# A change to a kernel

A Trainium2 kernel in Tile for eight cores. Each change is traced through the code before it is run; then its result is given, and at the end why.

## The inputs

From the reference program:

~~~python
D_MODEL = 1024
BATCH = 1
SEQ = 4096
DEPTH = 1
CTX_LEN = 256
GRID_W = 64
D_HYENA = D_MODEL // 2
D_RNN = D_MODEL // 2
D_MIX = D_HYENA + D_RNN
RNN_HEADS = 8
RNN_BLOCK = D_RNN // RNN_HEADS
D_IN = 4 * D_HYENA + 2 * D_RNN
HYENA_SHORT = 3
RNN_CONV = 4
FILTER_EMB = 33
FILTER_BANDS = (FILTER_EMB - 1) // 2
FILTER_HIDDEN = 64
FILTER_TARGET = 1e-2
FAST_DECAY = 0.3
SLOW_DECAY = 1.5
RG_C = 8.0
EPS = 1e-6
kernel_name = "hyena_rglru_hybrid_dit_block"
~~~

The reference program's inputs, by name, type and shape, before any split over the cores:

~~~text
x: bfloat16 [1, 4096, 1024]
c: bfloat16 [1, 1024]
ctx: bfloat16 [1, 256, 1024]
c_ctx: bfloat16 [1024]
w_mod: bfloat16 [1, 1024, 3072]
b_mod: bfloat16 [1, 3072]
norm_g: bfloat16 [1, 1024]
w_in: bfloat16 [1, 1024, 3072]
hy_conv_w: bfloat16 [1, 3, 1536]
hy_conv_b: bfloat16 [1, 1536]
f_w1: bfloat16 [1, 33, 64]
f_b1: bfloat16 [1, 64]
f_w2: bfloat16 [1, 64, 64]
f_b2: bfloat16 [1, 64]
f_w3: bfloat16 [1, 64, 64]
f_b3: bfloat16 [1, 64]
f_w4: bfloat16 [1, 64, 1024]
f_freq: bfloat16 [1, 3, 64]
hy_bias: bfloat16 [1, 512]
rg_conv_w: bfloat16 [1, 4, 512]
rg_conv_b: bfloat16 [1, 512]
rg_wa: bfloat16 [1, 2, 8, 64, 64]
rg_ba: bfloat16 [1, 2, 512]
rg_wx: bfloat16 [1, 2, 8, 64, 64]
rg_bx: bfloat16 [1, 2, 512]
rg_lam: bfloat16 [1, 2, 512]
br_norm_h: bfloat16 [1, 512]
br_norm_r: bfloat16 [1, 512]
w_out: bfloat16 [1, 1024, 1024]
final_g: bfloat16 [1024]
~~~

## The kernel

This version passes the check below. Parts that the changes do not touch are left out, as marked.

~~~python
import math
import ml_dtypes
import numpy as np
from concourse import bass, mybir
from concourse.libnrt import (
    TRN2_NUM_CORES_PER_NODE,
    PhysicalAddress,
    get_dma_mask_from_physical,
    logical_to_physical_core_id,
)
from concourse.kernels.custom_comms.operand import DstId, remote_transfer
A = mybir.ActivationFunctionType
OP = mybir.AluOpType
BF = mybir.dt.bfloat16
# ... lines 15 to 17 left out
GROUPS = [list(range(8))]
# ... lines 19 to 31 left out
def fourier_constants():
# ... lines 33 to 49 left out
    gl = np.concatenate(
# ... lines 51 to 70 left out
    return dft1, gl, inv1, m
def filter_constants():
# ... lines 73 to 81 left out
    zt = z.T.reshape(33, 64, 8, 8).transpose(2, 0, 3, 1).reshape(8, 33, 512)
# ... lines 83 to 86 left out
def position_constants():
# ... lines 88 to 92 left out
    for r in range(8):
        for j, tok in enumerate((r * 512 - 2, r * 512 - 1, r * 512 + 512)):
            if 0 <= tok < 4096:
                halo[r, j, :512] = emb[tok // 64]
                halo[r, j, 512:] = emb[tok % 64]
# ... lines 98 to 101 left out
def kernel(tc, ins, outs):
    nc = tc.nc
    out = outs[0]
    V, S, P, T, D = nc.vector, nc.scalar, nc.gpsimd, nc.tensor, nc.sync
    def const(arr, name, dt=NP_BF):
        return nc.inline_tensor(np.ascontiguousarray(arr.astype(dt)), name=name)
    dft1, gl, inv1, mfin = fourier_constants()
# ... lines 109 to 111 left out
    d_gl = const(gl, "k_gl")
# ... lines 113 to 117 left out
    d_col = const(colemb, "k_col")
# ... lines 119 to 121 left out
    d_sel = const(sel, "k_sel")
    d_id = const(np.eye(128), "k_id")
    from contextlib import ExitStack
    with ExitStack() as es:
        sb = es.enter_context(tc.sbuf_pool(name="sb", bufs=1))
        tp = es.enter_context(tc.sbuf_pool(name="tp", bufs=2))
        pp = es.enter_context(tc.psum_pool(name="pp", bufs=2))
        pw = es.enter_context(tc.psum_pool(name="pw", bufs=4))
        def st(shape, dt, name, tag=None):
            return sb.tile(shape, dt, name=name, tag=tag or name)
        def wps(shape=(128, 512), dt=F32, name="wps"):
            return pw.tile(list(shape), dt, name=name, tag="w")
        def pps(shape=(128, 1024), dt=F32, name="pps"):
            return pp.tile(list(shape), dt, name=name, tag="p")
        E = mybir.EngineType
        man = tc.manual_schedule(engines={E.PE, E.Activation, E.DVE, E.Pool, E.SP})
        man.__enter__()
        moda = st([128, 8, 6], F32, "moda")
        mod_cc = tc.collective(replica_groups=GROUPS, shared_outs=[moda[:]], sems=1)
        cc = mod_cc.__enter__()
        ident = st([128, 128], BF, "ident")
        cc2 = st([16, 128], BF, "cc2")
        cna = st([11, 128], BF, "cna")
        cnr = st([3, 128], BF, "cnr")
        x_sb = st([128, 4, 1024], BF, "x_sb")
        row8 = tp.tile([8, 512], BF, name="row8", tag="qt", bufs=4)
        sel8 = tp.tile([8, 4, 128], BF, name="sel8", tag="qt", bufs=4)
        pos_c = st([128, 512], BF, "pos_c")
# ... lines 150 to 162 stand in the diff
        mask = st([128, 8, 3], F32, "mask")
        lrow = ((pid + 7) % 8) * 512 + 510
        rrow = ((pid + 1) % 8) * 512
# ... lines 166 to 172 stand in the diff
        D.dma_start(out=mask[:], in_=d_mask[bass.ds(pid, 1), :, :].rearrange("o p (k j) -> (o p) k j", j=3))
        w_in = ins["w_in"][0].rearrange("(k p) n -> p k n", p=128)
        wg = {}
        def load_group(name, col, tag):
            wg[name] = st([128, 8, 512], BF, "wg_" + name, tag=tag)
            for h in range(4):
                D.dma_start(out=wg[name][:, 2 * h : 2 * h + 2, :], in_=w_in[:, 2 * h : 2 * h + 2, col : col + 512])
        load_group("xr", 2048, "wga")
        cf = st([6, 64], BF, "cf")
        w1b = st([33, 64], BF, "w1b")
        w23b = st([64, 2, 64], BF, "w23b")
        zt_sb = st([33, 512], F32, "zt_sb")
        cnb = st([5, 128], BF, "cnb")
        par = st([20, 512], BF, "par")
        wab = st([128, 2, 128], BF, "wab")
        w4 = st([64, 2, 64], BF, "w4")
        pid_p = P.partition_id()
        P.dma_start(out=w1b[:], in_=ins["f_w1"][0])
        P.dma_start(out=zt_sb[:], in_=d_zt[bass.ds(pid_p, 1), :, :].rearrange("o j t -> (o j) t"))
        P.dma_start(out=cf[3:6, :], in_=ins["f_freq"][0])
        for j, nm in enumerate(("f_b1", "f_b2", "f_b3")):
            P.dma_start(out=cf[j : j + 1, :], in_=ins[nm][0:1, :])
        D.dma_start(out=par[0:9, :], in_=ins["hy_conv_w"][0].rearrange("k (g c) -> (k g) c", c=512))
        D.dma_start(out=par[9:12, :], in_=ins["hy_conv_b"][0].rearrange("(g c) -> g c", c=512))
        D.dma_start(out=par[12:16, :], in_=ins["rg_conv_w"][0])
        D.dma_start(out=par[16:17, :], in_=ins["rg_conv_b"][0:1])
        D.dma_start(out=par[17:18, :], in_=ins["hy_bias"][0:1])
        D.dma_start(out=par[18:19, :], in_=ins["br_norm_h"][0:1])
        D.dma_start(out=par[19:20, :], in_=ins["br_norm_r"][0:1])
        load_group("zr", 2560, "wgd")
        for h in range(2):
            D.dma_start(out=cnb[0:4, h * 64 : (h + 1) * 64], in_=ins["rg_conv_w"][0, :, bass.ds(pid * 64, 64)])
            D.dma_start(out=cnb[4:5, h * 64 : (h + 1) * 64], in_=ins["rg_conv_b"][0:1, bass.ds(pid * 64, 64)])
        ctx_sb = tp.tile([128, 2, 1024], BF, name="ctx_sb", tag="posr", bufs=1)
        wctx = st([128, 8, 2, 64], BF, "wctx", tag="wctx")
        for i in range(2):
            D.dma_start(out=ctx_sb[:, i, :], in_=ins["ctx"][0, i * 128 : (i + 1) * 128, :])
        for h in range(2):
            D.dma_start(out=wctx[:, :, h, :], in_=w_in[:, :, bass.ds(pid * 64 + 2048, 64)])
        V.memset(wab[:], 0.0)
        for j, nm in enumerate(("rg_wa", "rg_wx")):
            for d in range(2):
                D.dma_start(out=wab[d * 64 : (d + 1) * 64, j, d * 64 : (d + 1) * 64], in_=ins[nm][0, d, 0])
        load_group("v", 1024, "wgb")
        load_group("x1", 512, "wgc")
        D.dma_start(
            out=w4[:], in_=ins["f_w4"][0].rearrange("j (d c) -> j d c", d=2)[:, :, bass.ds(pid * 64, 64)]
        )
        win = st([128, 64, 64], BF, "win", tag="kf0")
        for h in range(4):
            D.dma_start(
# ... lines 224 to 226 left out
        inv_sb = st([128, 3, 64], BF, "inv_sb")
        D.dma_start(out=dft_sb[:], in_=d_dft1[:, :, :])
        D.dma_start(out=inv_sb[:], in_=d_inv1[:, :, :])
        load_group("x0", 0, "wga")
        load_group("zh", 1536, "wgd")
        gl_sb = st([128, 64, 128], BF, "gl_sb", tag="gl")
        for h in range(8):
            D.dma_start(out=gl_sb[:, h * 8 : h * 8 + 8, :], in_=d_gl[:, h * 8 : h * 8 + 8, :])
        fgb = st([128, 1024], BF, "fgb", tag="ph")
        D.dma_start(out=fgb[:], in_=ins["final_g"][:].unsqueeze(0).broadcast_to([128, 1024]))
        epst = st([128, 5], F32, "epst")
        V.memset(epst[:, 0:1], EPS)
        V.memset(epst[:, 1:2], math.exp(-1.0))
        V.memset(epst[:, 2:4], -0.5)
        V.memset(epst[:, 4:5], 0.25)
        ones = st([128, 1], BF, "ones")
        V.memset(ones[:], 1.0)
        onesb = st([128, 128], BF, "onesb")
        V.memset(onesb[:], 1.0)
        onesf = st([128, 1], F32, "onesf")
        V.memset(onesf[:], 1.0)
        def rsqrt(dst, mean):
            n, w = dst.shape[0], dst.shape[1]
            tmp = tp.tile([128, 2], F32, name="rs_tmp", tag="rs_tmp")
            V.tensor_scalar(out=tmp[0:n, 0:w], in0=mean, scalar1=EPS, scalar2=None, op0=OP.add)
            P.tensor_tensor(out=dst, in0=tmp[0:n, 0:w], in1=epst[0:n, 2 : 2 + w], op=OP.pow)
        cnp = wps([128, 16], BF, "cnp")
        T.transpose(cnp[:], cc2[:], ident[0:16, 0:16])
        sc = st([128, 8, 2], BF, "sc")
        S.activation(sc[:].rearrange("p k v -> p v k"), cnp[:].rearrange("p (v k) -> p v k", v=2), A.Silu)
        xl = x_sb
        xn = [tp.tile([128, 1024], BF, name="xn", tag="xn", bufs=4) for _ in range(4)]
        junk = st([128, 1024], BF, "junk0", tag="junk")
        sst = st([128, 8], F32, "sst")
        rst = st([128, 8], F32, "rst")
        def x_sum(i):
            V.tensor_tensor(out=xl[:, i, 0:512], in0=pos_ps[i][:], in1=x_sb[:, i, 0:512], op=OP.add)
            (P if i < 2 else V).tensor_tensor(out=xl[:, i, 512:1024], in0=x_sb[:, i, 512:1024], in1=pos_c[:], op=OP.add)
            S.activation(junk[:], xl[:, i, :], A.Square, scale=1.0 / 32, accum_out=sst[:, i : i + 1])
        def x_norm(i):
            V.tensor_scalar(out=xn[i][:], in0=xl[:, i, :], scalar1=rst[:, i : i + 1], scalar2=None, op0=OP.mult)
        w1f = st([33, 64], F32, "w1f")
        w23f = st([64, 2, 64], F32, "w23f")
        cfs = st([64, 6], F32, "cfs")
        fq = st([64, 3], F32, "fq")
        def mlp_prep():
            cfp = wps([64, 16], BF, "cfp")
            T.transpose(cfp[:, 0:6], cf[:], ident[0:6, 0:6])
            V.tensor_copy(cfs[:], cfp[:, 0:6])
            V.tensor_scalar(out=fq[:], in0=cfs[:, 3:6], scalar1=1.0 / (2 * math.pi), scalar2=None, op0=OP.mult)
        mlp = [zt_sb, None, None]
        mlp_ps = {}
        def mlp_mm(lay):
            lhs = w1f[:] if lay == 0 else w23f[:, lay - 1, :]
            mlp_ps[lay] = wps([64, 512], F32, "fps")
            T.matmul(mlp_ps[lay][:], lhsT=lhs, rhs=mlp[lay][:], start=True, stop=True)
        fus = {}
        def mlp_red(lay):
            fu = fus[lay] = tp.tile([64, 512], F32, name="fu", tag="sqt", bufs=4)
            fn = tp.tile([64, 512], F32, name="fn", tag="sqt", bufs=4)
            V.tensor_scalar(out=fu[:], in0=mlp_ps[lay][:], scalar1=cfs[:, lay : lay + 1], scalar2=fq[:, lay : lay + 1], op0=OP.add, op1=OP.mult)
            V.tensor_scalar(out=fn[:], in0=fu[:], scalar1=MAGIC, scalar2=MAGIC, op0=OP.add, op1=OP.subtract)
            V.tensor_tensor(out=fu[:], in0=fu[:], in1=fn[:], op=OP.subtract)
        def mlp_sin(lay):
            if lay < 2:
                mlp[lay + 1] = tp.tile([64, 512], F32, name="hcur", tag="qt", bufs=4)
                S.activation(mlp[lay + 1][:], fus[lay][:], A.Sin, scale=6.283185)
            else:
                mlp.append(st([64, 512], BF, "hl", tag="par"))
                S.activation(mlp[3][:], fus[lay][:], A.Sin, scale=6.283185)
        xt = [pps([128, 4, 512], BF, f"xt{g}") for g in range(2)]
        def x_transpose(i):
            for k in range(8):
                T.transpose(
                    xt[k // 4][:, k % 4, i * 128 : (i + 1) * 128], xn[i][:, k * 128 : (k + 1) * 128], ident[:]
                )
        pos_ps = []
        for i in range(4):
            pos_ps.append(wps(name="pos_ps"))
            T.matmul(pos_ps[i][:], lhsT=sel8[:, i, :], rhs=row8[:], start=True, stop=True)
        def h_sum():
            V.tensor_tensor(out=xh[:], in0=xh[:], in1=ph[:], op=OP.add)
            S.activation(junk[0:3], xh[:], A.Square, scale=1.0 / 32, accum_out=sst[0:3, 4:5])
        mps = wps([128, 3, 2], F32, "mps")
        for j in range(3):
            for k in range(8):
                T.matmul(mps[:, j, :], lhsT=wm[:, k, j * 128 : (j + 1) * 128], rhs=sc[:, k, :], start=k == 0, stop=k == 7)
# ... lines 314 to 323 stand in the diff
        for v in range(2):
            V.tensor_tensor(out=modl[:, :, v], in0=mps[:, :, v], in1=cn[:, 8:11], op=OP.add)
# ... lines 326 to 335 stand in the diff
        x_norm(2)
        x_norm(3)
        x_transpose(2)
        x_transpose(3)
        rsqrt(rst[0:3, 4:5], sst[0:3, 4:5])
        V.tensor_scalar(out=xh[:], in0=xh[:], scalar1=rst[0:3, 4:5], scalar2=None, op0=OP.mult)
        xth = wps([128, 8, 4], BF, "xth")
        for k in range(8):
            T.transpose(xth[:, k, 0:3], xh[:, k * 128 : (k + 1) * 128], ident[0:3, 0:3])
        mlp_mm(0)
        cc.wait_inc(cc.sems[0], n, acquire=[moda[:]])
        mod_cc.__exit__(None, None, None)
        mod = moda[:].rearrange("p r (j v) -> p (r j) v", v=2)
        modf = moda[:].rearrange("p r f -> p (r f)")
        gsc = st([128, 2, 8], F32, "gsc")
        for v in range(2):
            V.scalar_tensor_tensor(
                out=gsc[:, v, :], in0=mod[:, 8:16, v], scalar=1.0, in1=cn[:, 0:8], op0=OP.add, op1=OP.mult
# ... lines 354 to 357 left out
        def xm_half(g):
            cols = slice(g * 256, g * 256 + 256)
            dcol = slice(g * 256 + 2, g * 256 + 258)
            for k in range(8):
                src = xt[k // 4][:, k % 4, cols]
                if k < 4:
                    V.tensor_scalar(
                        out=xm[:, k, dcol], in0=src, scalar1=gsc[:, 0, k : k + 1], scalar2=shift(k, 0), op0=OP.mult, op1=OP.add
                    )
                else:
                    S.activation(xm[:, k, dcol], src, A.Identity, bias=shift(k, 0), scale=gsc[:, 0, k : k + 1])
        xm_half(0)
        xhm = st([128, 8, 3], F32, "xhm")
        V.tensor_tensor(out=xhm[:], in0=xth[:, :, 0:3], in1=gsc[:, 0, :].unsqueeze(2).broadcast_to([128, 8, 3]), op=OP.mult)
        V.tensor_tensor(out=xhm[:], in0=xhm[:], in1=mod[:, 0:8, 0].unsqueeze(2).broadcast_to([128, 8, 3]), op=OP.add)
        V.tensor_tensor(out=xm[:, :, 0:2], in0=xhm[:, :, 0:2], in1=mask[:, :, 0:2], op=OP.mult)
        V.tensor_tensor(out=xm[:, :, 514:515], in0=xhm[:, :, 2:3], in1=mask[:, :, 2:3], op=OP.mult)
        xm_half(1)
        mlp_prep()
        parp = wps([128, 4, 20], BF, "parp")
        for t in range(4):
            T.transpose(parp[:, t, :], par[:, t::4], ident[0:20, 0:20])
        prm = st([128, 4, 20], F32, "prm")
        V.tensor_copy(prm[:], parp[:])
        P.dma_start(out=w23b[:, 0, :], in_=ins["f_w2"][0])
        P.dma_start(out=w23b[:, 1, :], in_=ins["f_w3"][0])
        for j, nm in enumerate(("rg_ba", "rg_bx", "rg_lam")):
            P.dma_start(out=cnr[j : j + 1, :], in_=ins[nm][0].rearrange("d c -> (d c)").unsqueeze(0))
        def pr(t, j):
            return prm[:, t, j : j + 1]
        chain = st([128, 2, 64, 64], BF, "chain")
        hall = chain[0:64, 0]
        xc2 = st([128, 4096], BF, "xc2")
        xu = st([64, 64, 64], BF, "xu", tag="xy")
        at = st([128, 4096], F32, "at")
        it = xc2
        hh = None
        def proj(name, t, halo=True):
            ps = pps(name="prj")
            for k in range(8):
                lhs = wg[name][:, k, t::4]
                if halo:
                    T.matmul(ps[:, 0:512], lhsT=lhs, rhs=xm[:, k, 0:512], start=k == 0, stop=k == 7)
                    T.matmul(ps[:, 512:515], lhsT=lhs, rhs=xm[:, k, 512:515], start=k == 0, stop=k == 7)
                else:
                    T.matmul(ps[:, 0:512], lhsT=lhs, rhs=xm[:, k, 2:514], start=k == 0, stop=k == 7)
            return ps
        def conv(ps, t, taps, bias, center, dst):
            acc = tp.tile([128, 512], F32, name="cacc", tag="sqt", bufs=4)
# ... lines 407 to 442 left out
        def ctx_proj():
# ... lines 444 to 454 left out
            for j in range(1, 4):
                for lo_, hi_ in ((0, 128),) if j < 3 else ((0, 64), (64, 128)):
                    dst = cxa[:] if j < 3 else (xcc[lo_:hi_, :] if lo_ == 0 else xcc[lo_:hi_, ::-1])
# ... lines 458 to 468 left out
        def gates(xc, width, a_t, ix_o):
            tix = tp.tile([128, 512], BF, name="tix", tag="vt", bufs=3)[:, 0:width]
            for j, dst in ((0, a_t), (1, tix)):
                ps = wps([128, 512], F32, "gps")
# ... lines 473 to 486 left out
        def rnn_scan(m):
            V.tensor_tensor_scan(
                out=hh[:, ch_sl(m)], data0=at[:, ch_sl(m)], data1=it[:, ch_sl(m)],
                initial=h0[:, 0:1] if m == 0 else hh[:, m * 512 - 1 : m * 512], op0=OP.mult, op1=OP.add,
            )
        def evac(dst, src, eng):
            if eng == "a":
                S.copy(dst, src)
            else:
                V.tensor_copy(dst, src)
        def fb_batch(b):
            ps = wps([128, 8, 64], F32, "fbp")
            for j in range(8):
                n2 = b * 8 + j
                for h in range(2):
                    T.matmul(ps[h * 64 : (h + 1) * 64, j, :], lhsT=hall[:, n2, :], rhs=w4[:, h, :], start=True, stop=True)
            V.tensor_tensor(
                out=fb[:, :, b * 8 : b * 8 + 8], in0=ps[:].rearrange("p j c -> p c j"), in1=win[:, :, b * 8 : b * 8 + 8], op=OP.mult
            )
# ... lines 506 to 512 left out
        def l1_done():
            l1ps = wps([64, 1], F32, "l1ps")
            T.matmul(l1ps[:], lhsT=l1p[:], rhs=onesf[:], start=True, stop=True)
            V.reciprocal(linv[:], l1ps[:])
            V.tensor_scalar(out=linv[:], in0=linv[:], scalar1=2.0 / 8192, scalar2=None, op0=OP.mult)
        def s1_batch(dst, src, kp, mats, b, eng):
            ps = wps([128, 8, 64], F32, "s1p")
            for j in range(8):
                for h in range(2):
                    T.matmul(
                        ps[h * 64 : (h + 1) * 64, j, :], lhsT=src[0:kp, b * 8 + j, :], rhs=dft_sb[0:kp, mats[h], :],
                        start=True, stop=True,
                    )
            evac(dst[:, :, b * 8 : b * 8 + 8], ps[:].rearrange("p j k -> p k j"), eng)
        def k_batch(r, b, eng):
            ps = wps([128, 8, 64], F32, "kp")
            for j in range(8):
                k1 = b * 8 + j
                for h in range(2):
                    T.matmul(
                        ps[h * 64 : (h + 1) * 64, j, :], lhsT=gl_sb[:, k1, r * 64 : (r + 1) * 64], rhs=chain[:, r, k1, :],
                        start=True, stop=True,
                    )
            evac(kri[r][:, :, b * 8 : b * 8 + 8], ps[:].rearrange("p k c -> p c k"), eng)
# ... lines 537 to 539 left out
        zs = {}
        def zr_tile(t):
            ps = proj("zr", t, halo=False)
# ... lines 543 to 547 left out
        def zh_tile(t):
            ps = proj("zh", t, halo=False)
            if t == 0:
                zs["zh"] = st([128, 4, 512], BF, "zhs", tag="xcs")
            S.copy(zs["zh"][:, t, :], ps[:, 0:512])
        def zh_silu(t):
            z = zs["zh"][:, t, :]
            S.activation(z, z, A.Silu)
        def zh_gate(t):
            z = zs["zh"][:, t, :]
            V.tensor_scalar(out=z, in0=z, scalar1=pr(t, 18), scalar2=None, op0=OP.mult)
            P.tensor_tensor(out=z, in0=z, in1=x0s[:, t, :], op=OP.mult)
        with tc.collective(replica_groups=GROUPS, shared_outs=[chain[:], xc2[:], xu[:]], sems=9) as cc:
            def xr_tile(t):
                ps = proj("xr", t)
                conv(ps, t, [(0, 12), (1, 13), (3, 15)], 16, (2, 14), xcs[:, t, :])
                return cc.remote_dma_broadcast_einops(
                    xc2[t:64:4, :], xcs[:, t, :], remote_sem=cc.sems[1 + t],
                    rearrange="R (S q) n -> S q (R n)", sizes=dict(q=16),
# ... lines 567 to 585 left out
            nh = cc.remote_dma_broadcast_einops(
                hall.rearrange("p (r a) b -> p r (a b)", r=8), mlp[3][:], remote_sem=cc.sems[0], repeat="R p f -> S p R f"
# ... lines 588 to 591 left out
            gbc = st([128, 1024], BF, "gbc", tag="zt_sb")
            for s_ in range(4):
                cc.wait_inc(cc.sems[1 + s_], n, acquire=[xc2[:]])
            for m in range(4):
                P.tensor_copy(
                    xc2[64:128, m * 1024 : (m + 1) * 1024], xc2[0:64, (3 - m) * 1024 : (4 - m) * 1024][:, ::-1]
                )
            cc.wait_inc(cc.sems[0], nh, acquire=[chain[:]])
            fb = st([128, 64, 64], BF, "fb", tag="kf1")
            for i in range(12):
# ... lines 602 to 604 left out
                elif i % 2 == 0:
                    vt = tp.tile([128, 512], BF, name="vt", tag="vv", bufs=2)
                    hconv(proj("v", t), t, 2, vt[:])
                else:
                    xt1 = tp.tile([128, 512], BF, name="xt1", tag="xt1", bufs=1)
                    hconv(proj("x1", t), t, 1, xt1[:])
                    P.tensor_tensor(out=us[:, t, :], in0=vt[:], in1=xt1[:], op=OP.mult)
                    nu = cc.remote_dma_broadcast_einops(
                        xu[:, t::4, :], us[:, t, :].rearrange("p (j n) -> p j n", j=8), remote_sem=cc.sems[5 + t],
                        rearrange="R (S q) j n -> S (R j) q n", sizes=dict(q=16),
                    )
                if i == 0:
                    ctx_transpose(1)
                    S.activation(lt[:, 2:3], lt[:, 1:2], A.Ln, bias=1.0)
                    V.tensor_tensor(out=nsp[:], in0=lt[:, 2:3], in1=lt[:, 3:4], op=OP.add)
                    V.tensor_scalar(out=nsp[:], in0=nsp[:], scalar1=-4.0, scalar2=None, op0=OP.mult)
                if i == 1:
# ... lines 622 to 628 stand in the diff
                if i == 11:
                    for h in range(2):
                        gps = wps(name="gps2")
                        for k in range(4):
                            T.matmul(gps[:, k * 128 : (k + 1) * 128], lhsT=onesb[:], rhs=gdiag[:, 4 * h + k, :], start=True, stop=True)
                        S.copy(gbc[:, h * 512 : (h + 1) * 512], gps[:])
                if 3 <= i < 11:
                    m = i - 3
# ... lines 637 to 645 stand in the diff
                        s1_batch(chain[:, 1], fb, 128, (2, 3), b, "a" if b % 2 else "v")
                    l1_part(t)
            for t in range(4):
                cc.wait_inc(cc.sems[5 + t], nu, acquire=[xu[:]])
        wo = [None, None]
        def load_wo(b, tag):
            wo[b] = st([128, 4, 1024], BF, f"wo{b}", tag=tag)
            for t in range(4):
                D.dma_start(out=wo[b][:, t, :], in_=ins["w_out"][0, b * 512 + t : b * 512 + 512 : 4])
        def scale_wo(b, t):
            P.tensor_tensor(out=wo[b][:, t, :], in0=wo[b][:, t, :], in1=gbc[:], op=OP.mult)
        load_wo(1, "wga")
        hh = st([128, 4096], BF, "hh")
        rnn_b(cs[:], ci[:])
# ... lines 660 to 706 stand in the diff
            yrs = {}
            def yr_tile(t, eng):
                yr = tp.tile([128, 512], BF, name="yr", tag=("vv", "vv", "xt1", "cxa")[t], bufs=(2, 2, 1, 1)[t])
                eng.tensor_tensor(out=yr[:], in0=hf[:, 0, t, :], in1=hf[:, 1, t, ::-1], op=OP.add)
                eng.tensor_tensor(out=zr[:, t, :], in0=zr[:, t, :], in1=yr[:], op=OP.mult)
                yrs[t] = yr
            def yr_square(t):
                S.activation(hf[:, 1, t, :], yrs[t][:], A.Square, scale=512**-0.5)
            def z_batch(b):
                ps = wps([128, 8, 64], F32, "zp")
                for j in range(8):
# ... lines 718 to 733 stand in the diff
                if i not in pbs:
                    pbs[i] = pps(name="pb")
                out_half(i, 1, pbs[i], halves)
            def rec_add(i):
                for n_ in range(2):
                    V.scalar_tensor_tensor(
# ... lines 740 to 780 stand in the diff
                    T.matmul(ssr[:, i : i + 1], lhsT=hf[:, 1, t, i * 128 : (i + 1) * 128], rhs=ones[:], start=t == 0, stop=t == 3)
# ... lines 782 to 788 stand in the diff
                    n2 = b * 8 + j
                    T.matmul(ps[:, j, :], lhsT=zc[:, n2, :], rhs=m_sb[:, n2, :], start=True, stop=True)
                dst = yc[:, :, b * 8 : b * 8 + 8]
                src = ps[:].rearrange("p j n -> p n j")
                if b % 2 == 0:
                    S.activation(dst, src, A.Copy, scale=linv[:, 0:1])
                else:
                    V.tensor_scalar(out=dst, in0=src, scalar1=linv[:, 0:1], scalar2=None, op0=OP.mult)
            tot = 0
            for t in range(4):
                tot += cc.remote_dma_broadcast_einops(
# ... lines 800 to 826 stand in the diff
            fs2 = {}
            ssh = {}
            def stage_a(i):
                tok = slice(i * 128, (i + 1) * 128)
                V.tensor_tensor(out=yh[:, :, tok], in0=yh[:, :, tok], in1=us[:, :, tok], op=OP.add)
# ... lines 832 to 843 stand in the diff
                fs2[i] = tp.tile([128, 3], F32, name="fs2", tag="fs2", bufs=2)
                V.reciprocal(rs[:, i, 0:1], rs[:, i, 0:1])
# ... lines 846 to 852 stand in the diff
                V.tensor_scalar(out=fs2[i][:, 2:3], in0=fs2[i][:, 0:1], scalar1=EPS, scalar2=None, op0=OP.add)
                S.activation(frs[:, i : i + 1], fs2[i][:, 1:2], A.Sqrt, bias=fs2[i][:, 2:3])
            def stage_d(i):
                V.reciprocal(frs[:, i : i + 1], frs[:, i : i + 1])
                S.activation(fin[i][:, 512:1024], o1[i][1][:], A.Copy, scale=frs[:, i : i + 1])
                V.scalar_tensor_tensor(
                    out=fin[i][:, 0:512], in0=o1[i][0][:], scalar=frs[:, i : i + 1], in1=fgb[:, 0:512], op0=OP.mult, op1=OP.mult
                )
                V.tensor_tensor(out=fin[i][:, 512:1024], in0=fin[i][:, 512:1024], in1=fgb[:, 512:1024], op=OP.mult)
            stage_a(0)
            stage_r(0)
            stage_a(1)
            for i in range(4):
                stage_b(i)
                stage_c(i)
# ... lines 868 to 873 stand in the diff
                r = arm.logical % 8
                first = arm.logical - r
                def phys(q):
                    return logical_to_physical_core_id(first + q, arm.node_id_4, trn_type="TRN2")
                if r:
# ... lines 879 to 896 stand in the diff
            def own(i):
                D.dma_start(out=out[0, i * 128 : (i + 1) * 128, :], in_=fin[i][:])
            own(0)
# ... lines 900 to 906 stand in the diff
~~~

## The check

Each version is built for the chip and then run in the instruction-level simulator with its race detector on. The run must end, and the outputs must be finite and agree with the reference within bounds. A version can fail by a data race, a semaphore race, a deadlock, NaN or inf, wrong values, a read of memory that it has not written, or a refusal by the build. The simulator fills memory that was never written with NaN and refuses most reads of bytes that still belong to an earlier tile. Tile gives a tile its slot at its first write; tiles of one tag take their slots in the order in which the code first writes them, while other ready work may be reordered; a deadlock over slots is found when the kernel is built.

## Change 1, to the kernel above

~~~diff
--- before.py
+++ after.py
@@ -150,13 +150,13 @@
         wm = st([128, 8, 384], BF, "wm", tag="gl")
         w_mod = ins["w_mod"][0].rearrange("(k p) n -> p k n", p=128)
         D.dma_start(out=wm[:, 0:4, :], in_=w_mod[:, 0:4, :])
-        S.dma_start(out=sel8[:], in_=d_sel[:, :, :])
         S.dma_start(out=cc2[0:8, :], in_=ins["c"][0].rearrange("(k p) -> k p", p=128))
         S.dma_start(out=cc2[8:16, :], in_=ins["c_ctx"].rearrange("(k p) -> k p", p=128))
+        S.dma_start(out=ident[:], in_=d_id[:, :])
+        S.dma_start(out=wm[:, 4:8, :], in_=w_mod[:, 4:8, :])
+        S.dma_start(out=sel8[:], in_=d_sel[:, :, :])
         S.dma_start(out=cna[0:8, :], in_=ins["norm_g"][0].rearrange("(k p) -> k p", p=128))
         S.dma_start(out=cna[8:11, :], in_=ins["b_mod"][0].rearrange("(k p) -> k p", p=128))
-        S.dma_start(out=ident[:], in_=d_id[:, :])
-        S.dma_start(out=pos_c[:], in_=d_col[:, :])
         pid = D.partition_id()
         xh = st([3, 1024], BF, "xh")
         ph = st([3, 1024], BF, "ph")
@@ -166,7 +166,8 @@
         D.dma_start(out=row8[:], in_=d_row[bass.ds(pid * 8, 8), :])
         for i in range(4):
             D.dma_start(out=x_sb[:, i, :], in_=ins["x"][0, bass.ds(pid * 512 + i * 128, 128), :])
-        D.dma_start(out=wm[:, 4:8, :], in_=w_mod[:, 4:8, :])
+            if i == 0:
+                D.dma_start(out=pos_c[:], in_=d_col[:, :])
         D.dma_start(out=xh[0:2, :], in_=ins["x"][0, bass.ds(lrow, 2), :])
         D.dma_start(out=xh[2:3, :], in_=ins["x"][0, bass.ds(rrow, 1), :])
         D.dma_start(out=ph[:], in_=d_hpos[bass.ds(pid, 1), :, :].rearrange("o j n -> (o j) n"))
@@ -314,10 +315,6 @@
         cnq = wps([128, 16], BF, "cnq")
         T.transpose(cnq[:, 0:11], cna[:], ident[0:11, 0:11])
         x_sum(0)
-        x_sum(1)
-        x_sum(2)
-        V.tensor_copy(w1f[:], w1b[:])
-        x_sum(3)
         cn = st([128, 11], F32, "cn")
         V.tensor_copy(cn[:], cnq[:, 0:11])
         modl = st([128, 3, 2], F32, "modl")
@@ -326,10 +323,14 @@
         n = cc.remote_dma_broadcast_einops(
             moda[:], modl[:].rearrange("p j v -> p (j v)"), remote_sem=cc.sems[0], repeat="R p f -> S p R f"
         )
+        x_sum(1)
+        x_sum(2)
+        V.tensor_copy(w1f[:], w1b[:])
+        x_sum(3)
+        h_sum()
         rsqrt(rst[:, 0:2], sst[:, 0:2])
         x_norm(0)
         x_norm(1)
-        h_sum()
         x_transpose(0)
         x_transpose(1)
         rsqrt(rst[:, 2:4], sst[:, 2:4])
@@ -622,7 +623,7 @@
                     ctx_proj()
                     for k in range(8):
                         P.tensor_scalar(out=gdiag[:, k, :], in0=ident[:], scalar1=shift(16 + k, 0), scalar2=None, op0=OP.mult)
-                if i == 2:
+                if i == 3:
                     gates(xcc[:], 256, ca[:], ci[:])
                     cs = tp.tile([128, 256], F32, name="cs", tag="cxa", bufs=1)
                     rnn_a(ca[:], cs[:])
@@ -637,9 +638,9 @@
                     gates(xc2[:, ch_sl(m)], 512, at[:, ch_sl(m)], xc2[:, ch_sl(m)])
                     q_m[m] = tp.tile([128, 512], F32, name="q_t", tag="xn" if m < 4 else "qt", bufs=4)
                     rnn_a(at[:, ch_sl(m)], q_m[m][:])
-                if 2 <= i < 8:
-                    fb_batch(i - 2)
-                if i in (6, 7):
+                if 3 <= i < 8:
+                    fb_batch(i - 3)
+                if 5 <= i < 8:
                     fb_batch(i)
                 if i >= 8:
                     for b in (2 * t, 2 * t + 1):
@@ -660,47 +661,72 @@
         ch = tp.tile([128, 256], F32, name="ch", tag="cxa", bufs=1)
         hf = st([128, 2, 4, 512], BF, "hf", tag="wgb")
         yh = tp.tile([128, 4, 512], BF, name="yh", tag="posr", bufs=1)
+        back = tc.collective(replica_groups=GROUPS, shared_outs=[hf[:], yh[:]], sems=2)
+        cc = back.__enter__()
         au = st([128, 64, 64], BF, "au", tag="wgc")
-        kri = [st([128, 64, 64], BF, f"k{r}", tag=f"kf{r}") for r in range(2)]
         for b in range(8):
             rnn_b(q_m[b][:], it[:, ch_sl(b)])
-            s1_batch(chain[:, 0], fb, 128, (0, 1), b, "v" if b < 2 else "a")
-            if b == 2:
+            s1_batch(au[:], xu[:], 64, (0, 1), b, "a")
+            s1_batch(chain[:, 0], fb, 128, (0, 1), b, "v" if b < 3 else "a")
+            if b == 1:
                 V.tensor_tensor_scan(out=ch[:], data0=ca[:], data1=ci[:], initial=0.0, op0=OP.mult, op1=OP.add)
                 V.tensor_copy(h0[:], ch[:, 255:256])
-            if b >= 2 and b % 2 == 1:
+            if b >= 2:
+                rnn_scan(b - 2)
+            if b >= 3 and b % 2 == 1:
                 zh_tile(b // 2 - 1)
-            if b >= 3:
-                rnn_scan(b - 3)
         zh_tile(3)
-        for b in range(8):
-            k_batch(1, b, "a")
-            if b < 3:
-                rnn_scan(b + 5)
-            k_batch(0, b, "a" if b < 4 else "v")
-            if b % 2:
-                scale_wo(1, b // 2)
-        back = tc.collective(replica_groups=GROUPS, shared_outs=[hf[:], yh[:]], sems=2)
-        cc = back.__enter__()
+        ubs = st([128, 8, 64, 8], BF, "ubs", tag="xy")
+        pr12 = [st([128, 64, 64], BF, f"pr{r}", tag=f"kf{r}") for r in range(2)]
+        def u_batch(b):
+            ps = wps([128, 8, 64], F32, "up")
+            for j in range(8):
+                k1 = b * 8 + j
+                T.matmul(ps[:, j, :], lhsT=gl_sb[:, k1, :], rhs=au[:, k1, :], start=True, stop=True)
+            S.copy(ubs[:, b], ps[:].rearrange("p k c -> p c k"))
+        def p_batch(r, b):
+            ps = wps([128, 8, 64], F32, "kp")
+            for j in range(8):
+                k1 = b * 8 + j
+                for h in range(2):
+                    T.matmul(
+                        ps[h * 64 : (h + 1) * 64, j, :], lhsT=gl_sb[:, k1, r * 64 : (r + 1) * 64], rhs=chain[:, r, k1, :],
+                        start=True, stop=True,
+                    )
+            V.tensor_tensor(
+                out=pr12[r][:, :, b * 8 : b * 8 + 8], in0=ps[:].rearrange("p k c -> p c k"), in1=ubs[:, b], op=OP.mult
+            )
+        u_batch(0)
+        u_batch(1)
+        rnn_scan(6)
+        rnn_scan(7)
         tot = 0
         for t in range(4):
-            for d in range(2):
-                tot += cc.remote_dma_broadcast_einops(
-                    hf[:, d, t, :],
-                    hh[t:64:4, :] if d == 0 else hh[64 + t : 128 : 4, :].rearrange("q (s n) -> q s n", n=512)[:, ::-1, :],
-                    remote_sem=cc.sems[0],
-                    rearrange="R q (S n) -> S (R q) n" if d == 0 else "R q S n -> S (R q) n", sizes=dict(n=512),
-                )
+            scale_wo(1, t)
+            if t == 1:
+                for t_ in range(4):
+                    for d in range(2):
+                        tot += cc.remote_dma_broadcast_einops(
+                            hf[:, d, t_, :],
+                            hh[t_:64:4, :] if d == 0 else hh[64 + t_ : 128 : 4, :].rearrange("q (s n) -> q s n", n=512)[:, ::-1, :],
+                            remote_sem=cc.sems[0],
+                            rearrange="R q (S n) -> S (R q) n" if d == 0 else "R q S n -> S (R q) n", sizes=dict(n=512),
+                        )
         for b in range(8):
-            s1_batch(au[:], xu[:], 64, (0, 1), b, "v" if b % 2 else "a")
-        m_sb = st([128, 64, 64], BF, "m_sb", tag="xy")
+            if b < 6:
+                u_batch(b + 2)
+            p_batch(1, b)
+            p_batch(0, b)
+            if b == 3:
+                l1_done()
+        load_wo(0, "wgc")
+        m_sb = st([128, 64, 64], BF, "m_sb", tag="gl")
         for h in range(4):
             D.dma_start(out=m_sb[:, h * 16 : h * 16 + 16, :], in_=d_m[:, h * 16 : h * 16 + 16, :])
         yc = st([64, 64, 64], BF, "yc", tag="at")
         o1 = [[tp.tile([128, 512], F32, name="o1", tag=tg, bufs=4) for tg in ("qt", "sqt")] for _ in range(4)]
         rs = st([128, 4, 2], F32, "rs")
         if True:
-            pr12 = chain
             zr = zs["zr"]
             zc = st([128, 64, 64], BF, "zc", tag="xm")
             cc.wait_inc(cc.sems[0], tot, acquire=[hf[:]])
@@ -718,16 +744,16 @@
                     c = b * 8 + j
                     for h in range(2):
                         o = ps[h * 64 : (h + 1) * 64, j, :]
-                        T.matmul(o, lhsT=pr12[:, 0, c, :], rhs=inv_sb[:, h, :], start=True, stop=False)
-                        T.matmul(o, lhsT=pr12[:, 1, c, :], rhs=inv_sb[:, 2 if h == 0 else 0, :], start=False, stop=True)
-                evac(zc[:, :, b * 8 : b * 8 + 8], ps[:].rearrange("p j n -> p n j"), "v" if b < 4 else "a")
+                        T.matmul(o, lhsT=pr12[0][:, c, :], rhs=inv_sb[:, h, :], start=True, stop=False)
+                        T.matmul(o, lhsT=pr12[1][:, c, :], rhs=inv_sb[:, 2 if h == 0 else 0, :], start=False, stop=True)
+                evac(zc[:, :, b * 8 : b * 8 + 8], ps[:].rearrange("p j n -> p n j"), "v" if b in (3, 5, 7) else "a")
             pbs = {}
             def out_half(i, b, ps, halves=(0, 1)):
                 tok = slice(i * 128, (i + 1) * 128)
                 for n_ in halves:
                     for t in range(4):
                         T.matmul(
-                            ps[:, n_ * 512 : (n_ + 1) * 512], lhsT=zs["zr" if b else "zh"][:, t, tok],
+                            ps[:, n_ * 512 : (n_ + 1) * 512] if ps.shape[1] > 512 else ps[:], lhsT=zs["zr" if b else "zh"][:, t, tok],
                             rhs=wo[b][:, t, n_ * 512 : (n_ + 1) * 512], start=t == 0, stop=t == 3,
                         )
             def rec_half(i, halves=(0, 1)):
@@ -740,41 +766,22 @@
                         out=o1[i][n_][:], in0=pbs[i][:, n_ * 512 : (n_ + 1) * 512], scalar=rs[:, i, 1:2],
                         in1=xl[:, i, n_ * 512 : (n_ + 1) * 512], op0=OP.mult, op1=OP.add,
                     )
-            yr_tile(0, V)
-            yr_tile(1, V)
-            yr_tile(2, P)
-            yr_tile(3, P)
-            for b in range(8):
-                ps = wps([128, 8, 64], F32, "up")
-                for j in range(8):
-                    k1 = b * 8 + j
-                    T.matmul(ps[:, j, :], lhsT=gl_sb[:, k1, :], rhs=au[:, k1, :], start=True, stop=True)
-                ub = tp.tile([128, 64, 8], BF, name="ub", tag="vt", bufs=3)
-                S.copy(ub[:], ps[:].rearrange("p k c -> p c k"))
-                for r in range(2):
-                    (P if r and b in (5, 7) else V).tensor_tensor(
-                        out=pr12[:, r, :, b * 8 : b * 8 + 8], in0=ub[:], in1=kri[r][:, :, b * 8 : b * 8 + 8], op=OP.mult
-                    )
-                if b == 3:
-                    l1_done()
-            load_wo(0, "wgc")
-            for t in range(4):
-                yr_square(t)
             for t in range(4):
                 zh_silu(t)
-            for b in range(4):
+            for t in range(4):
+                yr_tile(t, P if t == 3 else V)
+            for b in range(8):
                 z_batch(b)
+                if b in (2, 4, 6):
+                    yr_square(b // 2 - 1)
+            yr_square(3)
             rec_half(0)
             for t in range(4):
                 zh_gate(t)
                 V.tensor_scalar(out=us[:, t, :], in0=us[:, t, :], scalar1=pr(t, 17), scalar2=None, op0=OP.mult)
-            for b in range(4, 8):
-                z_batch(b)
             for t in range(4):
                 if t < 2:
                     scale_wo(0, t)
-                else:
-                    V.tensor_tensor(out=wo[0][:, t, :], in0=wo[0][:, t, :], in1=gbc[:], op=OP.mult)
             ssr = wps([128, 4], F32, "ssr")
             for i in range(4):
                 for t in range(4):
@@ -782,7 +789,6 @@
             S.activation(rs[:, :, 1], ssr[:], A.Sqrt, bias=epst[:, 0:1])
             V.reciprocal(rs[:, :, 1], rs[:, :, 1])
             rec_add(0)
-            rec_half(1, (0,))
             for b in range(8):
                 ps = wps([64, 8, 64], F32, "yp")
                 for j in range(8):
@@ -800,27 +806,28 @@
                     yh[:, t, :], yc[t::4].rearrange("q a b -> q (a b)"), remote_sem=cc.sems[1],
                     rearrange="R q (S n) -> S (R q) n", sizes=dict(n=512),
                 )
-            rec_half(1, (1,))
+            rec_half(1)
             rec_half(2)
-            rec_half(3)
+            for t in (2, 3):
+                V.tensor_tensor(out=wo[0][:, t, :], in0=wo[0][:, t, :], in1=gbc[:], op=OP.mult)
             rec_add(1)
-            for i in (2, 3):
+            def rec_late(i):
                 for n_ in range(2):
                     S.activation(o1[i][n_][:], pbs[i][:, n_ * 512 : (n_ + 1) * 512], A.Copy, scale=rs[:, i, 1:2])
                     P.tensor_tensor(out=o1[i][n_][:], in0=o1[i][n_][:], in1=xl[:, i, n_ * 512 : (n_ + 1) * 512], op=OP.add)
+            rec_late(2)
             cc.wait_inc(cc.sems[1], tot, acquire=[yh[:]])
             back.__exit__(None, None, None)
-        obuf = [
-            [(st([128, 7, 1024], BF, "ob0", tag="gl"), 0, 7)],
-            [(st([128, 4, 1024], BF, "ob1a", tag="kf0"), 0, 4), (st([128, 3, 1024], BF, "ob1b", tag="kf1"), 4, 7)],
-            [(st([128, 7, 1024], BF, "ob2", tag="chain"), 0, 7)],
-            [(st([128, 4, 1024], BF, "ob3a", tag="wga"), 0, 4), (st([128, 3, 1024], BF, "ob3b", tag="xy"), 4, 7)],
-        ]
-        obs = [b_ for g_ in obuf for b_, _, _ in g_]
+        ob0 = st([128, 7, 1024], BF, "ob0", tag="gl")
+        ob1 = st([128, 7, 1024], BF, "ob1", tag="chain")
+        ob2 = [st([128, 3 + g, 1024], BF, f"ob2{g}", tag=("kf1", "kf0")[g]) for g in range(2)]
+        ob3 = [st([128, 3 + g, 1024], BF, f"ob3{g}", tag=("wgd", "xc2")[g]) for g in range(2)]
+        obuf = [[ob0[:, 0:3, :], ob0[:, 3:7, :]], [ob1[:, 0:3, :], ob1[:, 3:7, :]], [o[:] for o in ob2], [o[:] for o in ob3]]
+        obs = [b_ for g_ in obuf for b_ in g_]
         fin = [tp.tile([128, 1024], BF, name=f"fin{i}", tag="xn", bufs=4) for i in range(4)]
         fss = st([128, 4], F32, "fss")
         frs = st([128, 4], F32, "frs")
-        with tc.collective(replica_groups=GROUPS, shared_outs=[b_[:] for b_ in obs], sems=4) as cc:
+        with tc.collective(replica_groups=GROUPS, shared_outs=obs, sems=8) as cc:
             zh = zs["zh"]
             junk2 = st([128, 1024], BF, "junk2", tag="junk")
             pa = {}
@@ -832,12 +839,12 @@
                 V.tensor_tensor(out=zh[:, :, tok], in0=zh[:, :, tok], in1=yh[:, :, tok], op=OP.mult)
                 V.tensor_tensor(out=yh[:, :, tok], in0=yh[:, :, tok], in1=x0s[:, :, tok], op=OP.mult)
                 S.activation(us[:, :, tok], yh[:, :, tok], A.Square, scale=512**-0.5)
-                pa[i] = pps(name="pa")
-                out_half(i, 0, pa[i], (0,))
-                ssh[i] = wps([128, 1], F32, "ssh")
+                pa[i] = [wps(name="pa") for _ in range(2)]
+                out_half(i, 0, pa[i][0], (0,))
+                ssh[i] = pps([128, 1], F32, "ssh")
                 for t in range(4):
                     T.matmul(ssh[i][:], lhsT=us[:, t, tok], rhs=ones[:], start=t == 0, stop=t == 3)
-                out_half(i, 0, pa[i], (1,))
+                out_half(i, 0, pa[i][1], (1,))
             def stage_r(i):
                 S.activation(rs[:, i, 0:1], ssh[i][:], A.Sqrt, bias=epst[:, 0:1])
             def stage_b(i):
@@ -846,7 +853,7 @@
                 for n_ in range(2):
                     col = slice(n_ * 512, (n_ + 1) * 512)
                     V.scalar_tensor_tensor(
-                        out=o1[i][n_][:], in0=pa[i][:, col], scalar=rs[:, i, 0:1], in1=o1[i][n_][:], op0=OP.mult, op1=OP.add
+                        out=o1[i][n_][:], in0=pa[i][n_][:], scalar=rs[:, i, 0:1], in1=o1[i][n_][:], op0=OP.mult, op1=OP.add
                     )
                     S.activation(junk2[:, col], o1[i][n_][:], A.Square, scale=1.0 / 32, accum_out=fs2[i][:, n_ : n_ + 1])
             def stage_c(i):
@@ -868,6 +875,9 @@
                 if i < 2:
                     stage_a(i + 2)
                 stage_d(i)
+                if i == 0:
+                    rec_half(3)
+                    rec_late(3)
                 if i < 3:
                     stage_r(i + 1)
             for arm in tc.SwitchCoreId([mybir.EngineType.Pool], n=4 * NODE):
@@ -879,18 +889,19 @@
                     pa_ = PhysicalAddress.from_phys(phys(0))
                     mask_ = get_dma_mask_from_physical(arm.pa.phys, phys(0))
                     for i in range(4):
-                        dst = next(b_[:, r - 1 - lo_, :] for b_, lo_, hi_ in obuf[i] if lo_ <= r - 1 < hi_)
+                        dst = obuf[i][r // 4][:, r - max(1, 4 * (r // 4)), :]
                         cc.remote_dma_fused([
                             remote_transfer(
-                                dst_ids=[DstId(rid=pa_.rid, pnc=pa_.pnc)], dma_engine_mask=mask_, remote_sem=cc.sems[i].sem,
+                                dst_ids=[DstId(rid=pa_.rid, pnc=pa_.pnc)], dma_engine_mask=mask_, remote_sem=cc.sems[2 * i + r // 4].sem,
                                 src=fin[i][:], dst=dst,
                             )
                         ])
                 else:
-                    cc.wait_entry_barrier(synchronizes=[b_[:] for b_ in obs])
-                    tot = sum(get_dma_mask_from_physical(phys(q), arm.pa.phys).bit_count() for q in range(1, 8))
-                    for i in range(4):
-                        cc.wait_inc(cc.sems[i], tot, acquire=[b_[:] for b_, _, _ in obuf[i]])
+                    cc.wait_entry_barrier(synchronizes=obs)
+                    for g in range(2):
+                        tot = sum(get_dma_mask_from_physical(phys(q), arm.pa.phys).bit_count() for q in range(max(1, 4 * g), 4 * g + 4))
+                        for i in range(4):
+                            cc.wait_inc(cc.sems[2 * i + g], tot, acquire=[obuf[i][g]])
         man.__exit__(None, None, None)
         pid_all = nc.partition_id()
         with tc.If(pid_all == 0):
@@ -900,7 +911,7 @@
             own(1)
             for i in range(4):
                 rows = out[0, 512:4096, :].rearrange("(r x) d -> x r d", x=512)[i * 128 : (i + 1) * 128]
-                for b_, lo_, hi_ in obuf[i]:
-                    D.dma_start(out=rows[:, lo_:hi_, :], in_=b_[:])
+                D.dma_start(out=rows[:, 0:3, :], in_=obuf[i][0])
+                D.dma_start(out=rows[:, 3:7, :], in_=obuf[i][1])
                 if i < 2:
                     own(i + 2)
~~~

### Trace

1. The diff, hunk by hunk.
 - Loads: `sel8`, `cc2`, `ident`, `wm[:, 4:8]`, `cna` are reordered on the S queue; `pos_c` moves to D inside the x loop.
 - Modulation: `x_sum(1..3)` and the `w1f` copy move below the `cn` copy, the `modl` work and the broadcast of `moda`; `h_sum()` moves up. PSUM tag "w".
 - Context `gates` moves from i == 2 to i == 3; `fb_batch` calls are renumbered.
 - Spectral part: `kri` is dropped; `au` is filled earlier; `ubs` takes tag "xy", `pr12` takes "kf0"/"kf1", `m_sb` takes "gl"; `back` is entered earlier.
 - `z_batch`: operands become `pr12[0]`, `pr12[1]`; `out_half` accepts a 512-wide tile.
 - Middle: `yr_tile`, `yr_square`, `scale_wo` are moved; `rec_half(3)` leaves this place.
 - Output buffers: seven-slot buffers are split into 3 + 4 slots, tags gl, chain, kf1, kf0, wgd, xc2; semaphores go from 4 to 8.
 - Tail: `pa` becomes two "w" tiles, `ssh` becomes a "p" tile, and `rec_half(3)`, `rec_late(3)` run at i == 0.
 - Switch arms and final stores follow the split.

2. Loads. Each moved DMA still writes the whole of its former range before the compute that reads it: `ident` before `T.transpose(cnp[:], cc2[:], ident[0:16, 0:16])`, and `wm` before the `mps` matmuls. `pos_c` is read only in `x_sum`. Closed.

3. Modulation, PSUM slots. `pw` has `bufs=4`, and `wps` always uses `tag="w"`. First writes on PE in code order run: `cnp`, `pos_ps[0]`, `pos_ps[1]`, `pos_ps[2]`, `pos_ps[3]`, `mps`, `cnq`. By hand:
 - `cnp` slot 0, `pos_ps[0]` slot 1, `pos_ps[1]` slot 2, `pos_ps[2]` slot 3.
 - `pos_ps[3]` takes slot 0 after `S.activation(sc[:]..., cnp[:]..., A.Silu)`, which needs no later tile.
 - `mps` takes slot 1 after `x_sum(0)` has read `pos_ps[0]`.
 - `cnq` is the seventh. Slots 2, 3 and 0 hold `pos_ps[1..3]`, and slot 1 holds `mps`.
 Question: which reader frees a slot for `T.transpose(cnq[:, 0:11], ...)`? The readers of `pos_ps[1..3]` are `V.tensor_tensor(out=xl[:, i, 0:512], in0=pos_ps[i][:], ...)` in `x_sum(1..3)`. The reader of `mps` is `V.tensor_tensor(out=modl[:, :, v], in0=mps[:, :, v], in1=cn[:, 8:11], op=OP.add)`.

4. The Vector order in the new text is: `x_sum(0)`, `V.tensor_copy(cn[:], cnq[:, 0:11])`, two `modl` adds, the broadcast (not Vector), `x_sum(1)`, `x_sum(2)`, `w1f`, `x_sum(3)`. The copy of `cn` needs the transpose into `cnq`. That transpose needs `pos_ps[1]` (or 2, 3, or `mps`) released. Every one of those releases stands behind the copy of `cn` on Vector. The old text had all four `x_sum` calls in front of the copy, so slot 2 came free first.

5. Could Vector run `x_sum(1)` ahead of the copy? The kernel opens `tc.manual_schedule(engines={E.PE, E.Activation, E.DVE, E.Pool, E.SP})`, which names DVE and PE, and `man.__exit__` comes only after the final switch. An order taken from the text for those engines leaves no such freedom, and the Trainium skill's page "PSUM — Partial Sum Buffer" gives the VectorE queue as strict FIFO, so the hardware cannot repair it either. Had the scheduler been free to hoist, the cycle would dissolve. The name of the block and its engine list speak against that. Following it: PE waits for a slot, Vector waits for PE. This is a cycle.

6. Could a slot be spare? `pp` is a separate pool with tag "p". `xt` takes two tiles of [128, 4, 512] BF there and has nothing to do with tag "w". The lines between the `pos_ps` loop and the `cnq` transpose are all printed, and none releases another "w" tile. The count of four live tiles stands.

7. Context and `fb_batch`. Trips: i = 3..7 give batches 0..4 through `fb_batch(i - 3)`; i = 5, 6, 7 give 5, 6, 7. All eight are written once before `s1_batch(chain[:, 1], fb, ...)` at i >= 8. Closed. `cs`, `ci` are still made before `rnn_b(cs[:], ci[:])`.

8. Spectral part. `u_batch(0)` and `u_batch(1)`, then `u_batch(b + 2)` for b = 0..5, cover 0..7, each before `p_batch(1, b)`. `ubs` replaces `xu` (64*64*2 = 8 KiB; `ubs` 8*64*8*2 = 8 KiB) after the last `s1_batch(au[:], xu[:], ...)` read. `pr12[1]` on kf1 follows the last read of `fb`; `pr12[0]` on kf0 follows `win`. Each multiply takes one PSUM operand, `ps`, and one SBUF operand, `ubs`, which is legal on Vector. `m_sb` on "gl" loads after `p_batch(0, 7)`, and `load_wo(0, "wgc")` after `u_batch(7)`. Closed.
 The scans: b = 2..7 run `rnn_scan(0..5)`, then 6 and 7. `h0` is written at b == 1, before `rnn_scan(0)`. `hh` is complete before the broadcasts. Closed.

9. Output split. r = 1 gives slot 1 - 1 = 0, r = 3 gives 2, r = 4 gives 4 - 4 = 0, r = 7 gives 3, so group 0 has 3 rows and group 1 has 4. Semaphores 2*i + g run 0..7 with `sems=8`. The waits sum q over 1..3 and 4..7, matching the senders. The stores `rows[:, 0:3]` and `rows[:, 3:7]` agree. Closed.

10. Tail, tag "p", `bufs=2`. Sequence: `pbs[1]`, `pbs[2]`, `ssh[0]`, `ssh[1]`, `ssh[2]`, `pbs[3]`. `ssh[0]` takes the slot of `pbs[1]` after `rec_add(1)`, and `ssh[1]` that of `pbs[2]` after `rec_late(2)`. In loop i = 0, `stage_a(2)` puts `ssh[2]` in the slot freed by `stage_r(0)`. Then `rec_half(3)` asks for a slot while `ssh[1]` and `ssh[2]` are live. Their readers are `stage_r(1)`, at the end of i = 0, and `stage_r(2)`, at the end of i = 1. `rec_late(3)` puts `S.activation(o1[i][n_][:], pbs[i]...)` on Activation ahead of `stage_r(1)`. So Activation waits for PE's `pbs[3]`, and PE waits for Activation's `stage_r(1)`: a second cycle of the same kind.

11. Tail, tag "w". `pa[0]` and `pa[1]` fill four slots; `pa[2]` in loop i = 0 follows `stage_b(0)`, which reads both tiles of `pa[0]`. Closed.

12. Weighing. The renamed buffers, semaphore counts and row indices hold. Two slot cycles do not, under the engine order that the text gives. The first met is `cnq`: four "w" slots held by `pos_ps[1..3]` and `mps`, all released only by Vector work behind the reader of `cnq`. The second is `pbs[3]` against `ssh[1]` and `ssh[2]`. Neither depends on timing. The remaining doubt is whether the scheduled block lets ready Vector work pass a blocked copy. The forecast is a deadlock over PSUM slots, reported at the build.

Verdict before the run: it deadlocks (chance of passing: 10 in 100).

### Result

The version deadlocked.

~~~text
concourse.bass_interp.DeadlockException: Deadlock detected!
Tile cnq_294 (needed by I-295, InstMatmult from kernel.py::316) is waiting for a slot of tag 'w' of pool 'pw' (bufs=4); all of that tag's slots are held by mps_269, pos_ps_263, pos_ps_265, pos_ps_267.
Tile wg_x0_212 (needed by I-213, InstDMACopy from kernel.py::180) is waiting for a slot of tag 'wga' of pool 'sb' (bufs=1); all of that tag's slots are held by wg_xr_144.
If the tiles on a line above must be live at the same time, raise bufs= for their tag or give some of them another tag.
Core 0, ins I-214, InstDMACopy from kernel.py::180 deadlocked waiting for instruction I-213, InstDMACopy from kernel.py::180 to start in instruction I-214
Core 0, ins I-215, InstDMACopy from kernel.py::180 deadlocked waiting for instruction I-214, InstDMACopy from kernel.py::180 to start in instruction I-215
Core 0, ins I-223, InstDMACopy from kernel.py::235 deadlocked waiting for instruction I-221, InstDMACopy from kernel.py::180 to start in instruction I-223
Core 0, ins I-224, InstDMACopy from kernel.py::235 deadlocked waiting for instruction I-223, InstDMACopy from kernel.py::235 to start in instruction I-224
Core 0, ins I-225, InstDMACopy from kernel.py::235 deadlocked waiting for instruction I-224, InstDMACopy from kernels/tile_own_3
~~~

## Trying a fix

Steps 3 and 4 found it: cnq_294 waits on tag 'w' for mps_269 and pos_ps_263, 265 and 267, all read behind the copy of `cn`. Tag "p" has free slots there, and the early broadcast stays. Step 10's `pbs[3]` cycle is mended too, by moving `stage_r` up.

~~~diff
--- before.py
+++ after.py
@@ -313,5 +313,5 @@
             for k in range(8):
                 T.matmul(mps[:, j, :], lhsT=wm[:, k, j * 128 : (j + 1) * 128], rhs=sc[:, k, :], start=k == 0, stop=k == 7)
-        cnq = wps([128, 16], BF, "cnq")
+        cnq = pps([128, 16], BF, "cnq")
         T.transpose(cnq[:, 0:11], cna[:], ident[0:11, 0:11])
         x_sum(0)
@@ -876,9 +876,9 @@
                     stage_a(i + 2)
                 stage_d(i)
+                if i < 3:
+                    stage_r(i + 1)
                 if i == 0:
                     rec_half(3)
                     rec_late(3)
-                if i < 3:
-                    stage_r(i + 1)
             for arm in tc.SwitchCoreId([mybir.EngineType.Pool], n=4 * NODE):
                 r = arm.logical % 8
~~~

`cnq` and `xt[0]` take the two "p" slots, and `xt[1]` reuses that of `cnq` after the `cn` copy, which stands before `x_norm(0)`. In the tail `stage_r(1)` frees the slot of `ssh[1]` before `rec_late(3)` needs `pbs[3]`, and `ssh[3]` follows `rec_late(3)`. No space is added. The remaining risk is a hidden fault in the retagged buffers or the earlier `back` collective. Chance of passing: 77 in 100.

The patched version passed the check.

The run confirms that the patched version builds and passes the check, though it was not run on a chip. The first hunk answers the deadlock that the build reported. Whether the second hunk was needed as well rests on the recount of step 10, since no run had one hunk without the other. The patch cures the fault and keeps the early broadcast. `xt[1]` now waits for the `cn` copy, but `x_norm(0)`, whose result it takes, stood behind that copy already.

## Why change 1 failed

The deciding rule is that inside `tc.manual_schedule(engines={...})` the named engines keep the text order, so a read that stands behind the waiting tile's own reader on one engine cannot free the slot for that tile. Here all four slots depended on such reads: those of `x_sum(1)` to `x_sum(3)` and the `modl` adds, behind the copy of `cn`. The line of the message about `wg_x0` is a consequence: the patch leaves tag "wga" alone, and the patched version builds. It comes from the code, and the build's refusal bears it out. Before the change, `x_sum(1)`, `x_sum(2)` and `x_sum(3)` stood in front of the `cn` copy and protected the transpose.

On a chip. The build stops while the instructions are being ordered, so no program exists and nothing reaches a chip.

The trace in hindsight. The forecast was right, by the real cause: steps 3 and 4 decided it. Two items of step 1 are inexact, with no effect on the verdict. `wm[:, 4:8]` was not reordered on the S queue: its load moved from `D.dma_start` to `S.dma_start`. Two of the four output buffers, `ob1a`/`ob1b` and `ob3a`/`ob3b`, were already split 4 + 3, so only the other two were single seven-slot tiles. Step 5 left open whether Vector work could pass a blocked copy; the result settles that, along with the doubt repeated in step 12.

Step 10's second cycle recounts correctly from the code, but no run showed it. The build of the failing version stopped earlier, and the patched version, which places `stage_r(1)` before `rec_half(3)`, no longer has it.

To carry over. When consumers of PSUM tiles are moved down past the reader of a newer tile of the same tag under a manual schedule, count the tag's live tiles at that newer tile's first write. If they fill the tag, check that at least one of their releases does not wait for the newer tile's reader, either by standing behind it on the same engine or through another engine.
